# Transformer layer: two gated feed-forwards around a two-branch attention mixer

A Trainium2 kernel in Tile, and a series of changes to it. Each change is traced through the code, then its result is given.

The kernel runs one layer on 512 tokens, with `x` stored feature-major and each projection matmul split by `mm3` into three F32R products. `mixer` drives a generator, `stream`, that issues the projection matmuls (three "v" items, four "qk" items, then gates "g" and branch-B inputs "b") and weaves its steps between the attention phases `scores_a`, `values_a`, `rope_t` and `attn_b`. PE instructions stay in code order because of `tc.manual_schedule(engines={mybir.EngineType.PE})`; Tile orders the other engines, inserts the waits and hands out slots. Two PSUM pools split the eight banks: four "mm" slots for accumulators from `bank()` and four "aux" slots for scores, transposes and statistics. Weight chunks pass through three slots each of "wr", "wh" and "wl", fetched two ahead.

## The inputs

The reference program's inputs, by name, type and shape:

~~~text
x: float32 [1, 512, 1024]
ffn1_norm: float32 [1, 1024]
ffn1_w1: float32 [1, 1024, 2816]
ffn1_w3: float32 [1, 1024, 2816]
ffn1_w2: float32 [1, 2816, 1024]
mix_norm: float32 [1, 1024]
w_in: float32 [1, 1024, 8192]
b_gate: float32 [1, 2048]
q_norm: float32 [1, 128]
k_norm: float32 [1, 128]
rel_bias: float32 [32, 24]
w_branch_a: float32 [1, 512, 1024]
w_branch_b: float32 [1, 1024, 1024]
w_out: float32 [1, 1024, 1024]
ffn2_norm: float32 [1, 1024]
ffn2_w1: float32 [1, 1024, 2816]
ffn2_w3: float32 [1, 1024, 2816]
ffn2_w2: float32 [1, 2816, 1024]
final_norm: float32 [1024]
~~~

## The kernel

This version passes the check below.

~~~python
import math
from contextlib import ExitStack
import numpy as np
import concourse.bass as bass
import concourse.bacc as bacc
import concourse.tile as tile
from concourse import mybir
from concourse.bass_utils import run_bass_kernel_spmd
F32 = mybir.dt.float32
F32R = mybir.dt.float32r
AF = mybir.ActivationFunctionType
ALU = mybir.AluOpType
PSUM = bass.MemoryType.PSUM
DRAM = bass.MemoryType.DRAM
AHEAD = 2
GAP_X = 23
GAP_V = 4
GAP_S = 2
GAP_B = 1
LAG = 1
T = 512
D = 1024
NK = 8
FF = 2816
NF = 22
EPS = 1e-6
GRID_W = 64
N_BUCKETS = 32
MAX_DISTANCE = 1024
NEG = -1e30
V0, V1, V2 = 383, 255, 255
NV = V0 + V1 + V2
HD_A = 64
HD_B = 128
G_FFN1, G_MIX, G_FFN2, G_FIN, G_BG = 0, 8, 16, 24, 32
GP = 896
NP = GP + 1024
def tile_at(li):
    if li < 4:
        return 256 * li, (256 if li < 3 else 128), (0 if li < 3 else 64)
    return GP + 256 * (li - 4), 256, 256
def f32(t):
    return t.bitcast(F32)
class Layer:
    def __init__(self, ctx, tc, a):
        self.tc, self.nc, self.a = tc, tc.nc, a
        ctx.enter_context(tc.manual_schedule(engines={mybir.EngineType.PE}))
        pool = lambda n, **k: ctx.enter_context(tc.tile_pool(name=n, **k))
        self.dram = pool("dram", bufs=1, space=DRAM)
        self.cst = pool("cst", bufs=1)
        self.wp = pool("wp", bufs=3)
        self.tmp = pool("tmp", bufs=4)
        self.psm = pool("psm", bufs=4, space=PSUM)
        self.psa = pool("psa", bufs=4, space=PSUM)
        nc = self.nc
        c = self.cst
        self.x = [c.tile([128, T], F32, name=f"x{d}") for d in range(NK)]
        self.par = c.tile([128, 48], F32, name="par")
        nc.scalar.dma_start(self.par, a["par"])
        self.ident = c.tile([128, 128], F32, name="ident")
        self.ones = c.tile([128, 1], F32, name="ones")
        nc.vector.memset(self.ones, 1.0)
        self.mhalf = c.tile([128, 4], F32, name="mhalf")
        nc.vector.memset(self.mhalf, -0.5)
        nc.scalar.activation(self.ones, self.ones, AF.Copy)
        self.r = c.tile([128, 8], F32, name="r")
        self.R = c.tile([128, T], F32, name="R")
        self.acc = c.tile([128, T], F32, name="acc")
        self.open_h()
        self.gate_d = self.dram.tile([16, 128, T], F32, name="gate_d")
        self.items = ([("v", g) for g in range(3)] + [("qk", h) for h in range(4)] + [("g", j) for j in range(6)]
                      + [("b", 0), ("g", 6), ("g", 7), ("b", 1), ("b", 2)] + [("g", j) for j in range(8, 16)])
        span = {"v": ("wav", 4), "qk": ("waq", 6), "g": ("wg", 1), "b": ("wb", 4)}
        self.order = [("w13a", i) for i in range(2 * NF)] + [("w2a", i) for i in range(NF)]
        for kind, n in self.items:
            name, m = span[kind]
            self.order += [(name, m * n + i) for i in range(m)]
        self.order += [("wab", i) for i in range(12)] + [("wo", i) for i in range(8)]
        self.order += [("w13b", i) for i in range(2 * NF)] + [("w2b", i) for i in range(NF)]
        self.ready, self.used = [], 0
    def open_h(self):
        self.hctx = ExitStack()
        hp = self.hctx.enter_context(self.tc.tile_pool(name="hp", bufs=1, side="right", reuse_waits="tile"))
        self.hH = [hp.tile([128, T], F32R, name=f"hH{d}") for d in range(NK)]
        self.hL = [hp.tile([128, T], F32R, name=f"hL{d}") for d in range(NK)]
    def split(self, dst_pool, src, shape, tagH, tagL):
        nc = self.nc
        H = dst_pool.tile(shape, F32R, tag=tagH, name=tagH)
        L = dst_pool.tile(shape, F32R, tag=tagL, name=tagL)
        nc.scalar.copy(H, src)
        nc.vector.tensor_sub(L, src, f32(H))
        return H, L
    def prefetch(self):
        name, n = self.order[len(self.ready)]
        raw = self.wp.tile([128, 1024], F32, tag="wr", name="wr")
        self.nc.sync.dma_start(raw, self.a[name][n])
        self.ready.append(self.split(self.wp, raw, [128, 1024], "wh", "wl"))
    def weights(self, name, n):
        assert self.order[self.used] == (name, n), (self.order[self.used], name, n)
        while len(self.ready) < min(len(self.order), self.used + 1 + AHEAD):
            self.prefetch()
        self.used += 1
        return self.ready[self.used - 1]
    def mm3(self, out, lH, lL, rH, rL, start, stop):
        mm = self.nc.tensor.matmul
        mm(out, lH, rH, start=start, stop=False)
        mm(out, lH, rL, start=False, stop=False)
        mm(out, lL, rH, start=False, stop=stop)
    def bank(self):
        return self.psm.tile([128, T], F32, tag="mm", name="mm")
    def aux(self, name):
        return self.psa.tile([128, T], F32, tag="aux", name=name)
    def feat(self, name, n, done):
        ps = self.bank()
        H, L = self.weights(name, n)
        for k in range(NK):
            s = slice(128 * k, 128 * k + 128)
            self.mm3(ps, H[:, s], L[:, s], self.hH[k], self.hL[k], k == 0, k == NK - 1)
            if k == NK - 1:
                done(ps)
            yield
    def pair(self, name, done):
        ws = [self.weights(name, c) for c in range(2)]
        banks = [self.bank() for _ in ws]
        for k in range(NK):
            s = slice(128 * k, 128 * k + 128)
            for c, (H, L) in enumerate(ws):
                self.mm3(banks[c], H[:, s], L[:, s], self.hH[k], self.hL[k], k == 0, k == NK - 1)
                if k == NK - 1:
                    done[c](banks[c])
                yield
    def token(self, name, n, toks, done):
        banks = [self.bank() for _ in toks]
        for c in range(4):
            H, L = self.weights(name, n + c)
            for j, (b, tok) in enumerate(zip(banks, toks)):
                for kk in range(2):
                    k = 2 * c + kk
                    s = slice(512 * kk, 512 * kk + 512)
                    self.mm3(b, tok(self.hH[k]), tok(self.hL[k]), H[:, s], L[:, s], k == 0, k == NK - 1)
                    if k == NK - 1:
                        done(j, b)
                    yield
    def block(self, name, n):
        if n % 8 == 0:
            self.cur = self.weights(name, n // 8)
        s = slice(128 * (n % 8), 128 * (n % 8) + 128)
        return self.cur[0][:, s], self.cur[1][:, s]
    def blocks(self, name, rows):
        n = 0
        for pairs, done in rows:
            ps = self.bank()
            for k, pair in enumerate(pairs):
                self.mm3(ps, *self.block(name, n), *pair, k == 0, k == len(pairs) - 1)
                n += 1
            done(ps)
    @staticmethod
    def weave(main, fill):
        for n in main:
            for _ in range(n):
                next(fill, None)
    def norm_h(self, d, g):
        nc = self.nc
        gc = self.par[:, g + d:g + d + 1]
        nc.scalar.activation(self.hH[d], self.x[d], AF.Copy, scale=gc)
        nc.vector.scalar_tensor_tensor(self.hL[d], self.x[d], gc, f32(self.hH[d]), op0=ALU.mult, op1=ALU.subtract)
    def norm_sq(self, d):
        nc = self.nc
        if d == 0:
            nc.scalar.activation(self.acc, self.x[d], AF.Square)
        else:
            sq = self.tmp.tile([128, T], F32, tag="sq", name="sq", bufs=2)
            nc.scalar.activation(sq, self.x[d], AF.Square)
            eng = nc.vector if d >= NK - 2 else nc.gpsimd
            eng.tensor_add(self.acc, self.acc, sq)
    def rpow(self, dst, src, inv):
        nc = self.nc
        n = dst.shape[-1]
        ms = self.tmp.tile([128, 4], F32, tag="ms", name="ms")[:, :n]
        nc.vector.tensor_scalar(ms, src, inv, EPS, op0=ALU.mult, op1=ALU.add)
        nc.gpsimd.tensor_tensor(dst, ms, self.mhalf[:, :n], op=ALU.pow)
    def stat_r(self, parts=None, tiles=range(4)):
        ps = self.aux("stat")
        todo = [(src, i) for src in parts or [self.acc[:, :]] for i in tiles]
        for n, (src, i) in enumerate(todo):
            c = 128 * (i - tiles[0]) if src.shape[-1] < T else 128 * i
            self.nc.tensor.matmul(ps[:, i:i + 1], src[:, c:c + 128], self.ones, start=n == 0, stop=n == len(todo) - 1)
        s = slice(tiles[0], tiles[-1] + 1)
        self.rpow(self.r[:, s], ps[:, s], 1.0 / D)
    def stat_R(self, tiles=range(4)):
        nc = self.nc
        pr = self.aux("rb")
        for i in tiles:
            nc.tensor.transpose(pr[:, 128 * i:128 * i + 128], self.r[:, i:i + 1].to_broadcast([128, 128]), self.ident)
        s = slice(128 * tiles[0], 128 * tiles[-1] + 128)
        nc.scalar.copy(self.R[:, s], pr[:, s])
    def stat_p(self):
        nc = self.nc
        nc.vector.tensor_copy(self.Rp.rearrange("p (r m) -> p r m", r=4), self.R.rearrange("p (m r) -> p r m", r=4))
        pr = self.aux("rps")
        for r in range(4):
            nc.tensor.transpose(pr[:, r:r + 1], self.Rp[0:1, 128 * r:128 * r + 128], self.ident[0:1, 0:1])
        nc.vector.tensor_copy(self.r[:, 4:8], pr[:, 0:4])
    def ffn(self, s, gnext, hooks, out=None):
        nc, tc = self.nc, self.tc
        with tc.tile_pool(name="g", bufs=1, reuse_waits="tile") as gp:
            g, t = [], {}
            def done1(ps):
                t[1] = self.tmp.tile([128, T], F32, tag="t", name="t1")
                nc.vector.tensor_mul(t[1], ps, self.R)
                nc.scalar.activation(t[1], t[1], AF.Silu)
            def done3(ps):
                t3 = self.tmp.tile([128, T], F32, tag="t", name="t3")
                nc.vector.tensor_mul(t3, ps, self.R)
                self.pin = nc.gpsimd.tensor_mul(t3, t[1], t3)
                g.append(self.split(gp, t3, [128, T], f"gH{len(g)}", f"gL{len(g)}"))
            held = []
            def later(fn):
                return lambda ps: fn(ps) if held is None else held.append((fn, ps))
            def up():
                if s == "a":
                    yield from self.pair("w13a", (later(done1), later(done3)))
                for f in range(s == "a", NF):
                    yield from self.feat("w13" + s, 2 * f, later(done1))
                    yield from self.feat("w13" + s, 2 * f + 1, later(done3))
            def down(d, ps):
                nc.vector.scalar_tensor_tensor(self.x[d], ps, 0.5, self.x[d], op0=ALU.mult, op1=ALU.add)
                if out is None:
                    self.norm_h(d, gnext)
                    self.norm_sq(d)
                    return
                self.norm_sq(d)
                nc.scalar.activation(self.x[d], self.x[d], AF.Copy, scale=self.par[:, gnext + d:gnext + d + 1])
            for n, _ in enumerate(up()):
                if n in hooks:
                    hooks[n]()
                    if hooks[n] == self.stat_R:
                        for fn, ps in held:
                            fn(ps)
                        held = None
            rows = [(g, lambda ps, d=d: down(d, ps)) for d in range(NK)]
            if out is None:
                self.blocks("w2" + s, rows)
                return
            self.blocks("w2" + s, rows[:-1])
            d = NK - 1
            ws = [self.block("w2" + s, d * NF + f) for f in range(NF)]
            halves = []
            def tail(hf):
                cs = slice(256 * hf, 256 * hf + 256)
                tiles = range(2 * hf, 2 * hf + 2)
                self.stat_r([self.acc[:, :], halves[hf]], tiles)
                yield
                self.stat_R(tiles)
                for e in range(NK):
                    y = self.x[e][:, cs]
                    (nc.gpsimd if e in (1, 4) else nc.vector).tensor_mul(y, y, self.R[:, cs])
                    (nc.scalar if hf and e % 2 else nc.sync).dma_start(out[e][:, cs], y)
                yield
            first = None
            for hf in range(2):
                cs = slice(256 * hf, 256 * hf + 256)
                ps = self.bank()
                for f in range(NF):
                    self.mm3(ps[:, 0:256], *ws[f], g[f][0][:, cs], g[f][1][:, cs], f == 0, f == NF - 1)
                    if hf and f in (4, 11):
                        next(first)
                xs = self.x[d][:, cs]
                nc.vector.scalar_tensor_tensor(xs, ps[:, 0:256], 0.5, xs, op0=ALU.mult, op1=ALU.add)
                sq = self.tmp.tile([128, 256], F32, tag="sqh", name="sqh", bufs=2)
                nc.scalar.activation(sq, xs, AF.Square)
                nc.scalar.activation(xs, xs, AF.Copy, scale=self.par[:, gnext + d:gnext + d + 1])
                halves.append(sq)
                first = first or tail(0)
            for _ in tail(1):
                pass
    def bias_load(self, bp):
        nc = self.nc
        self.bt = {}
        for k, shape in (("rel_bias", [32, 24]), ("onehot", [32, NV]), ("vmask", [8, NV])):
            self.bt[k] = bp.tile(shape, F32, name=k)
            nc.sync.dma_start(self.bt[k], self.a[k])
        self.bt["v"] = bp.tile([8, NV], F32, name="v")
        self.zd = self.dram.tile([8, 128, NV], F32, name="zd")
        self.vd = self.dram.tile([8, NV], F32, name="vd")
    def bias_rows(self):
        nc = self.nc
        v, o = self.bt["v"], 0
        for g, n in enumerate((V0, V1, V2)):
            ps = self.aux("bps")
            nc.tensor.matmul(ps[:8, :n], self.bt["rel_bias"][:, 8 * g:8 * g + 8], self.bt["onehot"][:, o:o + n], start=True, stop=True)
            nc.vector.scalar_tensor_tensor(v[:, o:o + n], ps[:8, :n], 8.0, self.bt["vmask"][:, o:o + n], op0=ALU.mult, op1=ALU.add)
            o += n
        nc.gpsimd.dma_start(self.vd, v)
    def bias_spread(self, h):
        src = self.vd[h]
        with self.tc.issue_after(self.pin.ins):
            self.nc.gpsimd.dma_start(self.zd[h], bass.AP(tensor=src.tensor, offset=src.offset, ap=[[0, 128], [1, NV]]))
    def stream(self):
        nc = self.nc
        for kind, n in self.items:
            if kind == "v":
                toks = [(lambda t, r=r: t[:, r:T:4]) if n else (lambda t, r=r: t[:, 128 * r:128 * r + 128]) for r in range(4)]
                def done(j, b, g=n):
                    rc = self.r[:, j + (4 if g else 0):j + (5 if g else 1)]
                    if j % 2:
                        nc.vector.tensor_scalar(self.V[g][:, j, :], b, rc, None, op0=ALU.mult)
                    else:
                        nc.scalar.activation(self.V[g][:, j, :], b, AF.Copy, scale=rc)
                yield from self.token("wav", 4 * n, toks, done)
            elif kind == "qk":
                qk = {}
                for j, (part, g) in enumerate([(0, 0), (1, 0), (0, 1), (1, 1), (0, 2), (1, 2)]):
                    def done(ps, part=part, g=g):
                        t = self.ap.tile([128, T], F32, tag="qk", name="qk", bufs=10)
                        if g == 0:
                            nc.vector.tensor_mul(t, ps, self.R)
                        else:
                            nc.vector.tensor_mul(t.rearrange("p (r m) -> p r m", r=4),
                                                 ps.rearrange("p (m r) -> p r m", r=4),
                                                 self.Rp.rearrange("p (r m) -> p r m", r=4))
                        qk[part, g] = t
                    yield from self.feat("waq", 6 * n + j, done)
                self.qk[n] = qk
            elif kind == "g":
                def done(ps, j=n):
                    z = self.tmp.tile([128, T], F32, tag="t", name="z")
                    nc.vector.tensor_mul(z, ps, self.R)
                    nc.sync.dma_start(self.gate_d[j], z)
                yield from self.feat("wg", n, done)
            else:
                toks = [(lambda t, i=i: t[:, 128 * i:128 * i + 128]) for i in range(4)]
                yield from self.token("wb", 4 * n, toks, lambda i, b, grp=n: self.rope(grp, i, b))
            self.past.add((kind, n))
    def until(self, fill, item):
        while item not in self.past:
            next(fill)
    def scores_a(self, hp, res):
        nc, ap, qk = self.nc, self.ap, self.qk[hp]
        W = []
        for h in range(2):
            w = ap.tile([128, T], F32, tag="W", name="W", bufs=3)
            src = self.zd[2 * hp + h]
            nc.sync.dma_start(w[:, 0:256], bass.AP(tensor=src.tensor, offset=src.offset + 127, ap=[[NV - 1, 128], [1, 256]]))
            nc.sync.dma_start(w[:, 256:512].rearrange("p (a c) -> p a c", a=2),
                              bass.AP(tensor=src.tensor, offset=src.offset + V0 + 127, ap=[[NV - 1, 128], [V1, 2], [1, 128]]))
            W.append(w)
        P = [ap.tile([128, NP], F32, tag="P", name="P", bufs=2) for _ in range(2)]
        MX = ap.tile([128, 8, 2], F32, tag="MX", name="MX", bufs=2)
        SO = ap.tile([128, 2, 8, 4], F32, tag="SO", name="SO", bufs=2)
        for pair in range(4):
            banks = [self.aux("S") for _ in range(2)]
            heads = []
            for h in range(2):
                hs, ps, mv = slice(64 * h, 64 * h + 64), banks[h], []
                for u in range(2):
                    li = 2 * pair + u
                    n, o = tile_at(li)[1], 256 * u
                    if li < 3:
                        mv.append((ps[:, o:o + n], qk[0, 0][hs, 64 + 128 * li:192 + 128 * li],
                                   qk[1, 0][hs, 128 * li:128 * li + 256]))
                    elif li == 3:
                        mv += [(ps[64 * e:64 * e + 64, o:o + 128], qk[0, 0][hs, 448 * e:448 * e + 64],
                                qk[1, 0][hs, 384 * e:384 * e + 128]) for e in range(2)]
                    else:
                        c = slice(128 * (li - 4), 128 * (li - 4) + 128)
                        mv += [(ps[:, o + 128 * (g - 1):o + 128 * g], qk[0, g][hs, c], qk[1, g][hs, c]) for g in (1, 2)]
                heads.append(mv)
            for both in zip(*heads):
                for args in both:
                    nc.tensor.matmul(*args, start=True, stop=True)
            for h in range(2):
                for u in range(2):
                    li = 2 * pair + u
                    off, n, w0 = tile_at(li)
                    nc.vector.tensor_tensor_reduce(P[h][:, off:off + n], banks[h][:, 256 * u:256 * u + n], W[h][:, w0:w0 + n],
                                                   HD_A ** -0.5, -3e38, op0=ALU.add, op1=ALU.max,
                                                   accum_out=MX[:, li, h:h + 1])
            yield GAP_S
        for h in range(2):
            nc.vector.tensor_scalar(SO[:, 0, :, h], MX[:, :, h], -1.0, None, op0=ALU.mult)
            for li in range(8):
                off, n, _ = tile_at(li)
                sl = P[h][:, off:off + n]
                nc.scalar.activation(sl, sl, AF.Exp, bias=SO[:, 0, li, h:h + 1], scale=1.0,
                                     accum_out=SO[:, 0, li, 2 + h:3 + h])
        d0 = self.dram.tile([T, 4], F32, name=f"d0_{hp}")
        d1 = self.dram.tile([T, 4], F32, name=f"d1_{hp}")
        nview = lambda d: d[64:448].rearrange("(i p) s -> p i s", p=128)
        pview = lambda d: d.rearrange("(p r) s -> p r s", r=4)
        q = nc.sync
        q.dma_start(nview(d0), SO[:, 0, 0:3, :])
        for e in range(2):
            q.dma_start(d0[448 * e:448 * e + 64], SO[64 * e:64 * e + 64, 0, 3, :])
        q.dma_start(pview(d1), SO[:, 0, 4:8, :])
        q.dma_start(SO[:, 1, 4:8, :], pview(d0))
        q.dma_start(SO[:, 1, 0:3, :], nview(d1))
        for e in range(2):
            q.dma_start(SO[64 * e:64 * e + 64, 1, 3, :], d1[448 * e:448 * e + 64])
        MN = ap.tile([128, 8, 2], F32, tag="MN", name="MN", bufs=2)
        nc.vector.tensor_tensor(MN, SO[:, 0, :, 0:2], SO[:, 1, :, 0:2], op=ALU.min)
        E = ap.tile([128, 2, 8, 2], F32, tag="E", name="E", bufs=2)
        for s in range(2):
            nc.vector.tensor_sub(E[:, s], MN, SO[:, s, :, 0:2])
        nc.scalar.activation(E, E, AF.Exp)
        L = ap.tile([128, 2, 8, 2], F32, tag="L", name="L", bufs=2)
        nc.vector.tensor_mul(L, E, SO[:, :, :, 2:4])
        nc.vector.tensor_add(MN, L[:, 0], L[:, 1])
        nc.vector.reciprocal(MN, MN)
        F = ap.tile([128, 8, 2], F32, tag="F", name="F", bufs=2)
        nc.vector.tensor_mul(F, E[:, 0], MN)
        res += [P, F]
        yield GAP_X
    def values_a(self, hp, P, F):
        nc, ap, V = self.nc, self.ap, self.V
        po = self.bank()
        pend = []
        def flush():
            for both in zip(*pend.pop(0)):
                for oc, v, p, st, sp in both:
                    nc.tensor.matmul(oc, v, p, start=st, stop=sp)
        def scale(stage):
            for h in range(2):
                for li in (2 * stage, 2 * stage + 1):
                    off, n, _ = tile_at(li)
                    sl = P[h][:, off:off + n]
                    nc.vector.tensor_scalar(sl, sl, F[:, li, h:h + 1], None, op0=ALU.mult)
        scale(0)
        for stage in range(4):
            nb = 3 if stage == 1 else 4
            c0 = 512 * stage if stage < 2 else GP + 512 * (stage - 2)
            heads = []
            for h in range(2):
                ps = self.aux("T")
                pt = ap.tile([128, T], F32, tag="PT", name="PT", bufs=4)
                for b in range(nb):
                    nc.tensor.transpose(ps[:, 128 * b:128 * b + 128], P[h][:, c0 + 128 * b:c0 + 128 * b + 128], self.ident)
                cp = nc.scalar.copy if h else nc.vector.tensor_copy
                cp(pt[:, :128 * nb], ps[:, :128 * nb])
                fs = slice(128 * hp + 64 * h, 128 * hp + 64 * h + 64)
                out = po[64 * h:64 * h + 64]
                vt = lambda g, j: V[g][:, j, fs]
                pc = lambda b, n=128, o=0: pt[:, 128 * b + o:128 * b + o + n]
                qn = lambda i: out[:, 64 + 128 * i:192 + 128 * i]
                if stage == 0:
                    mv = [(qn(0), vt(0, 0), pc(0)), (qn(0), vt(0, 1), pc(1)), (qn(1), vt(0, 1), pc(2)), (qn(1), vt(0, 2), pc(3))]
                elif stage == 1:
                    mv = [(qn(2), vt(0, 2), pc(0)), (qn(2), vt(0, 3), pc(1)), (out[:, 0:64], vt(0, 0), pc(2, 64)),
                          (out[:, 448:512], vt(0, 3), pc(2, 64, 64))]
                else:
                    r0 = 2 * (stage - 2)
                    mv = [(out[:, r0 + u // 2:T:4], vt(1 + u % 2, r0 + u // 2), pc(u)) for u in range(4)]
                heads.append([(*m, stage == 0 and n == 0, stage == 3 and n == 3) for n, m in enumerate(mv)])
            pend.append(heads)
            if len(pend) > 1:
                flush()
            if stage < 3:
                scale(stage + 1)
            yield GAP_V
        flush()
        nc.scalar.copy(self.oH[hp], po)
        nc.vector.tensor_sub(self.oL[hp], po, f32(self.oH[hp]))
    def rope_tables(self, bp):
        nc, a = self.nc, self.a
        cs = bp.tile([128, 4, 2, 64], F32, name="cs")
        nc.sync.dma_start(cs, a["cs"])
        gq = bp.tile([128, 2, 2, 64], F32, name="gq")
        nc.sync.dma_start(gq, a["gqk"])
        self.tabs = []
        for w in range(2):
            GC = bp.tile([128, 4, 2, 64], F32, name=f"GC{w}")
            GS = bp.tile([128, 4, 2, 64], F32, name=f"GS{w}")
            for i in range(4):
                for half in range(2):
                    for dst, e in ((GC, 0), (GS, 1)):
                        nc.vector.scalar_tensor_tensor(dst[:, i, half], gq[:, w, half], 1.0 if w else HD_B ** -0.5, cs[:, i, e],
                                                       op0=ALU.mult, op1=ALU.mult)
            self.tabs.append((GC, GS))
        self.bp = bp
        self.roped = {}
    def rope(self, grp, i, b):
        nc, bp = self.nc, self.bp
        nh = 2 if grp == 0 else 4
        GC, GS = self.tabs[1 if grp == 0 else 0]
        rc = self.r[:, i:i + 1]
        w = 128 * nh
        xk = bp.tile([128, T], F32, tag="xk", name="xk", bufs=4)
        nc.scalar.activation(xk[:, :w], b[:, :w], AF.Copy, scale=rc)
        if grp == 0:
            nc.scalar.activation(self.vH[:, i, :], b[:, 256:512], AF.Copy, scale=rc)
            nc.vector.scalar_tensor_tensor(self.vL[:, i, :], b[:, 256:512], rc, f32(self.vH)[:, i, :], op0=ALU.mult, op1=ALU.subtract)
        sq = self.tmp.tile([128, T], F32, tag="sq", name="sqb", bufs=2)
        nc.scalar.activation(sq[:, :w], xk[:, :w], AF.Square)
        ss = self.tmp.tile([128, 4], F32, tag="ss", name="ss")
        nc.vector.tensor_reduce(ss[:, :nh], sq[:, :w].rearrange("p (h d) -> p h d", d=128), axis=mybir.AxisListType.X, op=ALU.add)
        rs = self.tmp.tile([128, 4], F32, tag="rs", name="rs")
        self.rpow(rs[:, :nh], ss[:, :nh], 1.0 / HD_B)
        x4 = xk[:, :w].rearrange("p (h e d) -> p h e d", h=nh, e=2)
        bc = lambda t: t[:, i].unsqueeze(1).to_broadcast([128, nh, 2, 64])
        xa = bp.tile([128, 4, 2, 64], F32, tag="xa", name="xa", bufs=2)[:, :nh]
        xb = bp.tile([128, 4, 2, 64], F32, tag="xb", name="xb", bufs=2)[:, :nh]
        nc.vector.tensor_mul(x4, x4, rs[:, :nh].unsqueeze(2).unsqueeze(3).to_broadcast([128, nh, 2, 64]))
        nc.vector.tensor_mul(xa, x4, bc(GC))
        nc.gpsimd.tensor_mul(xb, x4, bc(GS))
        nc.vector.tensor_sub(x4[:, :, 0], xa[:, :, 0], xb[:, :, 1])
        nc.vector.tensor_add(x4[:, :, 1], xb[:, :, 0], xa[:, :, 1])
        self.roped[grp, i] = xk
    def rope_t(self, grp, first, gap):
        nc = self.nc
        nh = 2 if grp == 0 else 4
        dH = self.kH if grp == 0 else self.qH[:, 4 * (grp - 1):4 * grp]
        dL = self.kL if grp == 0 else self.qL[:, 4 * (grp - 1):4 * grp]
        for i in range(4):
            yield gap if i else first
            xk = self.roped.pop((grp, i))
            w = 128 * nh
            pt = self.aux("Tq")
            for h in range(nh):
                nc.tensor.transpose(pt[:, 128 * h:128 * h + 128], xk[:, 128 * h:128 * h + 128], self.ident)
            pv = pt[:, :w].rearrange("p (h t) -> p h t", t=128)
            s = slice(128 * i, 128 * i + 128)
            nc.scalar.copy(dH[:, :, s], pv)
            nc.vector.tensor_sub(dL[:, :, s], pv, f32(dH)[:, :, s])
    def attn_b(self, pp):
        nc = self.nc
        qH, qL, kH, kL, vH, vL = self.qH, self.qL, self.kH, self.kL, self.vH, self.vL
        P, po, pend = {}, {}, []
        def score(h, i):
            ps = self.aux("Sb")
            s = slice(128 * i, 128 * i + 128)
            self.mm3(ps, qH[:, h, s], qL[:, h, s], kH[:, h // 4, :], kL[:, h // 4, :], True, True)
            nm = pp.tile([128, 1], F32, tag="nm", name="nm", bufs=4)
            nc.vector.tensor_reduce(nm, ps, axis=mybir.AxisListType.X, op=ALU.max, negate=True)
            p = pp.tile([128, T], F32, tag="P", name="Pb", bufs=8 + LAG)
            lq = pp.tile([128, 1], F32, tag="lq", name="lq", bufs=4)
            nc.scalar.activation(p, ps, AF.Exp, bias=nm, scale=1.0, accum_out=lq)
            nc.vector.reciprocal(lq, lq)
            nc.vector.tensor_scalar(p, p, lq, None, op0=ALU.mult)
            P[h, i] = p
        def flip(h, k):
            pt = self.aux("Tb")
            for j in range(4):
                nc.tensor.transpose(pt[:, 128 * j:128 * j + 128], P[h, j][:, 128 * k:128 * k + 128], self.ident)
            H, L = self.split(pp, pt, [128, T], "PTH", "PTL")
            fs = slice(128 * (h // 4), 128 * (h // 4) + 128)
            pend.append((h, k, vH[:, k, fs], vL[:, k, fs], H, L, k == 0, k == 3))
        def value():
            h, k, *args = pend.pop(0)
            if k == 0:
                po[h] = self.bank()
            self.mm3(po[h], *args)
            if k == 3:
                nc.scalar.copy(qH[:, h, :], po[h])
                nc.vector.tensor_sub(qL[:, h, :], po[h], f32(qH)[:, h, :])
        for s in range(37 + LAG):
            if s < 32:
                score(s // 4, s % 4)
            t = s - 4 - LAG
            if 0 <= t < 32:
                flip(t // 4, t % 4)
            if pend and t > 0:
                value()
            yield GAP_B
        assert not pend
    def mixer(self):
        nc, tc = self.nc, self.tc
        self.past, self.qk = set(), {}
        fill = self.stream()
        with tc.tile_pool(name="oA", bufs=1, reuse_waits="tile") as oa:
            self.oH = [oa.tile([128, T], F32R, name=f"oH{h}") for h in range(4)]
            self.oL = [oa.tile([128, T], F32R, name=f"oL{h}") for h in range(4)]
            with tc.tile_pool(name="A", bufs=1, reuse_waits="tile") as ap:
                self.ap = ap
                self.Rp = ap.tile([128, T], F32, name="Rp")
                self.V = [ap.tile([128, 4, 512], F32, name=f"V{g}") for g in range(3)]
                for n, fn in ((7, self.stat_r), (5, self.stat_R), (5, self.stat_p)):
                    for _ in range(n):
                        next(fill)
                    fn()
                for hp in range(4):
                    self.until(fill, ("qk", hp))
                    res = []
                    self.weave(self.scores_a(hp, res), fill)
                    self.weave(self.values_a(hp, *res), fill)
            self.until(fill, ("g", 5))
            with tc.tile_pool(name="B", bufs=1, reuse_waits="tile") as bp:
                self.qH = bp.tile([128, 8, T], F32R, name="qH")
                self.qL = bp.tile([128, 8, T], F32R, name="qL")
                with tc.tile_pool(name="KV", bufs=1, reuse_waits="tile") as kv:
                    self.kH = kv.tile([128, 2, T], F32R, name="kH")
                    self.kL = kv.tile([128, 2, T], F32R, name="kL")
                    self.vH = kv.tile([128, 4, 256], F32R, name="vH")
                    self.vL = kv.tile([128, 4, 256], F32R, name="vL")
                    with tc.tile_pool(name="Bp", bufs=1, reuse_waits="tile") as b2:
                        self.rope_tables(b2)
                        self.until(fill, ("b", 0))
                        self.weave(self.rope_t(0, 4, 4), fill)
                        self.until(fill, ("b", 1))
                        self.weave(self.rope_t(1, 6, 6), fill)
                        self.until(fill, ("b", 2))
                        self.weave(self.rope_t(2, 6, 6), fill)
                    with tc.tile_pool(name="Ba", bufs=2, reuse_waits="tile") as pp:
                        self.weave(self.attn_b(pp), fill)
                for _ in fill:
                    pass
                self.hctx.close()
                with tc.tile_pool(name="M", bufs=1, reuse_waits="tile") as mp:
                    mH = [mp.tile([128, T], F32R, name=f"mH{d}") for d in range(NK)]
                    mL = [mp.tile([128, T], F32R, name=f"mL{d}") for d in range(NK)]
                    m = {}
                    def gate(j):
                        z = mp.tile([128, T], F32, tag="z", name="zg", bufs=4)
                        nc.sync.dma_start(z, self.gate_d[j])
                        nc.scalar.activation(z, z, AF.Sigmoid, bias=self.par[:, G_BG + j:G_BG + j + 1])
                        return z
                    def done_a(d, ps):
                        m[d] = mp.tile([128, T], F32, tag="ma", name="ma", bufs=2)
                        nc.vector.tensor_mul(m[d], ps, gate(d))
                    def done_b(d, ps):
                        z = gate(NK + d)
                        nc.vector.tensor_mul(z, ps, z)
                        nc.vector.tensor_add(z, z, m[d])
                        nc.scalar.copy(mH[d], z)
                        nc.vector.tensor_sub(mL[d], z, f32(mH[d]))
                    def done_o(d, ps):
                        nc.vector.tensor_add(self.x[d], self.x[d], ps)
                        self.norm_h(d, G_FFN2)
                        self.norm_sq(d)
                    oa_p = list(zip(self.oH, self.oL))
                    ob_p = [(self.qH[:, k, :], self.qL[:, k, :]) for k in range(8)]
                    rows = []
                    for d in range(NK):
                        rows += [(oa_p, lambda ps, d=d: done_a(d, ps)), (ob_p, lambda ps, d=d: done_b(d, ps))]
                    self.blocks("wab", rows)
                    self.open_h()
                    mm = list(zip(mH, mL))
                    self.blocks("wo", [(mm, lambda ps, d=d: done_o(d, ps)) for d in range(NK)])
    def layer(self, out):
        nc, tc = self.nc, self.tc
        raws = [self.wp.tile([128, 1024], F32, tag="wr", name="wr") for _ in range(2)]
        self.ready = [tuple(self.wp.tile([128, 1024], F32R, tag=t, name=t) for t in ("wh", "wl")) for _ in range(2)]
        for d in range(NK):
            nc.sync.dma_start(self.x[d], self.a["x"][d])
            if d % 2 == 0:
                s = slice(128 * d, 128 * d + 256)
                for c in range(2):
                    nc.sync.dma_start(raws[c][:, s], self.a["w13a"][c][:, s])
            self.norm_h(d, G_FFN1)
            if d % 2 == 0:
                for raw, (H, L) in zip(raws, self.ready):
                    nc.scalar.copy(H[:, s], raw[:, s])
                    nc.vector.tensor_sub(L[:, s], raw[:, s], f32(H)[:, s])
        nc.sync.dma_start(self.ident, self.a["ident"])
        def squares():
            for d in range(NK):
                self.norm_sq(d)
        with tc.tile_pool(name="bt", bufs=1, side="right") as bp:
            hooks = {8: squares, 22: self.stat_r, 26: self.stat_R, 40: lambda: self.bias_load(bp), 60: self.bias_rows}
            for h in range(8):
                hooks[80 + 16 * h] = lambda h=h: self.bias_spread(h)
            self.ffn("a", G_MIX, hooks)
        self.mixer()
        self.ffn("b", G_FIN, {7: self.stat_r, 12: self.stat_R}, out)
        self.hctx.close()
def t5_bucket(rel):
    n = N_BUCKETS // 2
    e = n // 2
    ab = np.abs(rel)
    af = np.maximum(ab, 1).astype(np.float32)
    large = e + (np.log(af / e) / math.log(MAX_DISTANCE / e) * (n - e)).astype(np.int32)
    large = np.minimum(large, n - 1)
    return np.where(rel > 0, n, 0) + np.where(ab < e, ab, large)
def constants():
    d0 = np.arange(V0) - 191
    d1 = np.arange(V1) - 127
    d2 = np.arange(V2) - 127
    rel = np.concatenate([d0, 4 * d1, 4 * d2])
    ok = np.concatenate([np.abs(d0) <= 64, np.abs(d1) <= 64, d2 % 4 == 0])
    onehot = (np.arange(N_BUCKETS)[:, None] == t5_bucket(rel)[None, :]).astype(np.float32)
    vmask = np.broadcast_to(np.where(ok, 0.0, 8.0 * NEG).astype(np.float32), (8, NV))
    t = np.arange(T)
    freq = (10000.0 ** (-np.arange(32) / 32)).astype(np.float32)
    ang = np.concatenate([(t // GRID_W).astype(np.float32)[:, None] * freq,
                          (t % GRID_W).astype(np.float32)[:, None] * freq], axis=-1).astype(np.float64)
    cs = np.stack([np.cos(ang), np.sin(ang)], axis=1).astype(np.float32)
    cs = cs.reshape(4, 128, 2, 64).transpose(1, 0, 2, 3)
    return {"onehot": onehot, "vmask": vmask, "cs": cs, "ident": np.eye(128, dtype=np.float32)}
def feat_chunks(w):
    k, n = w.shape
    return w.reshape(k // 128, 128, n // 128, 128).transpose(2, 1, 0, 3).reshape(n // 128, 128, k)
def block_chunks(w):
    k, n = w.shape
    b = w.reshape(k // 128, 128, n // 128, 128).transpose(2, 0, 1, 3).reshape(-1, 8, 128, 128)
    return b.transpose(0, 2, 1, 3).reshape(-1, 128, 1024)
def token_chunks(w):
    k, n = w.shape
    return w.reshape(4, 2, 128, n // 512, 512).transpose(3, 0, 2, 1, 4).reshape(-1, 128, 1024)
def arrange(inp):
    p = {k: np.asarray(v) for k, v in inp.items()}
    out = constants()
    out["x"] = p["x"][0].T.reshape(NK, 128, T)
    col = lambda v: v.reshape(-1, 128).T
    par = np.concatenate([col(p["ffn1_norm"][0]), col(p["mix_norm"][0]), col(p["ffn2_norm"][0]),
                          col(p["final_norm"]), col(p["b_gate"][0])], axis=1)
    out["par"] = par
    out["rel_bias"] = p["rel_bias"]
    half = np.concatenate([np.arange(0, 128, 2), np.arange(1, 128, 2)])
    gqk = np.stack([p["q_norm"][0][half], p["k_norm"][0][half]]).reshape(1, 2, 2, 64)
    out["gqk"] = np.broadcast_to(gqk, (128, 2, 2, 64))
    for s, n in (("a", 1), ("b", 2)):
        w1 = feat_chunks(p[f"ffn{n}_w1"][0])
        w3 = feat_chunks(p[f"ffn{n}_w3"][0])
        out["w13" + s] = np.stack([w1, w3], axis=1).reshape(2 * NF, 128, 1024)
        out["w2" + s] = block_chunks(p[f"ffn{n}_w2"][0])
    w = p["w_in"][0]
    wa = w[:, :4608].reshape(D, 3, 3, 512)
    qk = wa[:, 0:2].reshape(D, 2, 3, 4, 128).transpose(0, 3, 2, 1, 4).reshape(D, 24 * 128)
    out["waq"] = feat_chunks(qk)
    out["wav"] = token_chunks(wa[:, 2].reshape(D, 1536))
    wq = w[:, 4608:5632].reshape(D, 8, 128)[:, :, half].reshape(D, 1024)
    wk = w[:, 5632:5888].reshape(D, 2, 128)[:, :, half].reshape(D, 256)
    out["wb"] = token_chunks(np.concatenate([wk, w[:, 5888:6144], wq], axis=1))
    out["wg"] = feat_chunks(w[:, 6144:])
    out["wab"] = block_chunks(np.concatenate([p["w_branch_a"][0], p["w_branch_b"][0]], axis=0))
    out["wo"] = block_chunks(p["w_out"][0])
    return {k: np.ascontiguousarray(v) for k, v in out.items()}
def emit(tc, aps, out):
    with ExitStack() as ctx:
        Layer(ctx, tc, aps).layer(out)
def kernel(**inputs):
    arrays = arrange(inputs)
    nc = bacc.Bacc("TRN2", target_bir_lowering=False, num_devices=1)
    aps = {k: nc.dram_tensor(f"in_{k}", v.shape, mybir.dt.from_np(v.dtype), kind="ExternalInput").ap()
           for k, v in arrays.items()}
    out = nc.dram_tensor("out_y", (NK, 128, T), F32, kind="ExternalOutput").ap()
    with tile.TileContext(nc) as tc:
        emit(tc, aps, out)
    res = run_bass_kernel_spmd(nc, [{f"in_{k}": v for k, v in arrays.items()}], core_ids=[0])
    y = np.asarray(res.results[0]["out_y"]).reshape(D, T).T
    return np.ascontiguousarray(y)[None]
~~~

## The check

Each version is built for the chip and then run in the instruction-level simulator with its race detector on. The run must end, and the outputs must be finite and agree with the reference within bounds. A version can fail by a data race (a PSUM bank conflict among them), a semaphore race, a deadlock, NaN or inf, wrong values, a read of memory that it has not written, or a refusal by the build. The simulator fills memory that was never written with NaN and refuses most reads of bytes that still belong to an earlier tile. Tile gives a tile its slot at its first write; tiles of one tag take their slots in the order in which the code first writes them, while other ready work may be reordered; a deadlock over slots is found when the kernel is built.

## Change 1, to the kernel above

~~~diff
--- before.py
+++ after.py
@@ -345,7 +345,7 @@
             nc.sync.dma_start(w[:, 256:512].rearrange("p (a c) -> p a c", a=2),
                               bass.AP(tensor=src.tensor, offset=src.offset + V0 + 127, ap=[[NV - 1, 128], [V1, 2], [1, 128]]))
             W.append(w)
-        P = [ap.tile([128, NP], F32, tag="P", name="P", bufs=2) for _ in range(2)]
+        P = [ap.tile([128, NP], F32, tag="P", name="P", bufs=4) for _ in range(2)]
         MX = ap.tile([128, 8, 2], F32, tag="MX", name="MX", bufs=2)
         SO = ap.tile([128, 2, 8, 4], F32, tag="SO", name="SO", bufs=2)
         for pair in range(4):
~~~

The change raises the slot count of tag "P" in pool "A" from two to four, so that the probability tiles of two head pairs can hold slots together. Two things are to be checked: whether pool "A" with four [128, NP] slots fits in SBUF beside the other pools open at that time, and whether each P slot is reused only after `values_a` has finished transposing its earlier tile.

Pool "A" holds `Rp` (2 KiB per partition), three `V` tiles of 8 KiB, ten "qk" slots, three "W" slots and four "PT" slots of 2 KiB each, and 1.375 KiB for MX, SO, MN, E, L and F. One [128, NP] tile with NP = 1920 takes 7.5 KiB. Two P slots make 76.375 KiB, and four make 91.375 KiB.

Open beside it are "cst" with about 20.8 KiB (eight `x` tiles, `R`, `acc`, `ident`, `par`), "wp" with nine slots of 4 KiB, "tmp" with about 14.4 KiB, "hp" with 32 KiB and "oA" with 16 KiB. They sum to about 119.2 KiB. The Trainium skill's SBUF page gives about 208 KiB usable per partition on trn2, so about 88.8 KiB remain. Pool "A" is more than 2 KiB too large.

The slot order itself is sound: with four slots a pair's P follows the tiles of two pairs earlier, whose transposes are already issued. The pool that should hold these slots cannot be placed.

Verdict: the build refuses it.

Result: the version was refused by the build.

~~~text
ValueError: Not enough space for pool "A" with 91.375 kb per partition, max_allocated=0 in MemoryType.SB. There was 88.6875 kb per partition left
  Pool allocated at kernel.py:572
  line 737, in kernel: emit(tc, aps, out)
  line 728, in emit: with ExitStack() as ctx:
~~~

## Change 2, to the kernel above

~~~diff
--- before.py
+++ after.py
@@ -13,7 +13,7 @@
 PSUM = bass.MemoryType.PSUM
 DRAM = bass.MemoryType.DRAM
 AHEAD = 2
-GAP_X = 23
+GAP_X = 28
 GAP_V = 4
 GAP_S = 2
 GAP_B = 1
@@ -312,7 +312,7 @@
                 qk = {}
                 for j, (part, g) in enumerate([(0, 0), (1, 0), (0, 1), (1, 1), (0, 2), (1, 2)]):
                     def done(ps, part=part, g=g):
-                        t = self.ap.tile([128, T], F32, tag="qk", name="qk", bufs=10)
+                        t = self.ap.tile([128, T], F32, tag="qk", name="qk", bufs=9)
                         if g == 0:
                             nc.vector.tensor_mul(t, ps, self.R)
                         else:
@@ -339,13 +339,13 @@
         nc, ap, qk = self.nc, self.ap, self.qk[hp]
         W = []
         for h in range(2):
-            w = ap.tile([128, T], F32, tag="W", name="W", bufs=3)
+            w = ap.tile([128, T], F32, tag="W", name="W", bufs=2)
             src = self.zd[2 * hp + h]
             nc.sync.dma_start(w[:, 0:256], bass.AP(tensor=src.tensor, offset=src.offset + 127, ap=[[NV - 1, 128], [1, 256]]))
             nc.sync.dma_start(w[:, 256:512].rearrange("p (a c) -> p a c", a=2),
                               bass.AP(tensor=src.tensor, offset=src.offset + V0 + 127, ap=[[NV - 1, 128], [V1, 2], [1, 128]]))
             W.append(w)
-        P = [ap.tile([128, NP], F32, tag="P", name="P", bufs=2) for _ in range(2)]
+        P = [ap.tile([128, NP], F32, tag="P", name="P", bufs=4) for _ in range(2)]
         MX = ap.tile([128, 8, 2], F32, tag="MX", name="MX", bufs=2)
         SO = ap.tile([128, 2, 8, 4], F32, tag="SO", name="SO", bufs=2)
         for pair in range(4):
@@ -410,7 +410,6 @@
         F = ap.tile([128, 8, 2], F32, tag="F", name="F", bufs=2)
         nc.vector.tensor_mul(F, E[:, 0], MN)
         res += [P, F]
-        yield GAP_X
     def values_a(self, hp, P, F):
         nc, ap, V = self.nc, self.ap, self.V
         po = self.bank()
@@ -577,11 +576,17 @@
                     for _ in range(n):
                         next(fill)
                     fn()
+                held = None
                 for hp in range(4):
                     self.until(fill, ("qk", hp))
                     res = []
                     self.weave(self.scores_a(hp, res), fill)
-                    self.weave(self.values_a(hp, *res), fill)
+                    if held:
+                        self.weave(self.values_a(hp - 1, *held), fill)
+                    held = res
+                for _ in range(GAP_X):
+                    next(fill)
+                self.weave(self.values_a(3, *held), fill)
             self.until(fill, ("g", 5))
             with tc.tile_pool(name="B", bufs=1, reuse_waits="tile") as bp:
                 self.qH = bp.tile([128, 8, T], F32R, name="qH")
~~~

The change runs `values_a` of each head pair after the next pair's `scores_a`, with four P slots, nine qk slots, two W slots and 28 fill steps before the last `values_a`. Two things are to be checked: whether pool "A" fits in SBUF, and whether `po` and the "mm" banks of the fill running beside the last `values_a` can all get slots in PE order.

Pool "A" now counts `Rp` 2 KiB, `V` 24, nine "qk" slots 18, two "W" slots 4, four P slots 30, "PT" 8 and 1.375 for small tiles: 87.375 KiB. The other open pools take about 119.2 of 208 KiB, so it fits.

Count fill steps from the start of `stream`. A "v" or "b" item takes 32, a "qk" item 48, a "g" item 8, so `("b", 0)` begins at step 337. `until` for head pair 3 stops at 289, `scores_a` adds 8 and `values_a(2, ...)` adds 16: 313. With `GAP_X` at 28 the fill reaches 341, where `token` is writing its third bank.

Stage 0 of the last `values_a` yields four more steps, and step 343 opens the fourth bank. All four "mm" slots are taken. The first `flush()` then writes `po`, which needs a fifth. The earliest of the four banks closes at step 362, whose matmuls stand behind that `flush()` on the in-order PE. `po` waits for banks whose last matmuls wait for `po`: a deadlock.

Verdict: it deadlocks.

Result: the version deadlocked.

~~~text
DeadlockException: Deadlock detected!
Tile wh_4810 (needed by I-4812, InstTensorCopy from kernel.py::90) is waiting for a slot of tag 'wh' (without tag= or offset=, a tile's tag is its name) of pool 'wp' (bufs=3); all of that tag's slots are held by wh_4640, wh_4677, wh_4730.
Tile mm_4696 (needed by I-4749, InstMatmult from kernel.py::420) is waiting for a slot of tag 'mm' (without tag= or offset=, a tile's tag is its name) of pool 'psm' (bufs=4); all of that tag's slots are held by mm_4671, mm_4672, mm_4673, mm_4674.
Tile wr_5072 (needed by I-5073, InstDMACopy from kernel.py::96) is waiting for a slot of tag 'wr' (without tag= or offset=, a tile's tag is its name) of pool 'wp' (bufs=3); all of that tag's slots are held by wr_4808, wr_4926, wr_5033.
[cut]
~~~

## Change 3, to the kernel above

~~~diff
--- before.py
+++ after.py
@@ -13,7 +13,7 @@
 PSUM = bass.MemoryType.PSUM
 DRAM = bass.MemoryType.DRAM
 AHEAD = 2
-GAP_X = 23
+GAP_X = 8
 GAP_V = 4
 GAP_S = 2
 GAP_B = 1
@@ -312,7 +312,7 @@
                 qk = {}
                 for j, (part, g) in enumerate([(0, 0), (1, 0), (0, 1), (1, 1), (0, 2), (1, 2)]):
                     def done(ps, part=part, g=g):
-                        t = self.ap.tile([128, T], F32, tag="qk", name="qk", bufs=10)
+                        t = self.ap.tile([128, T], F32, tag="qk", name="qk", bufs=9)
                         if g == 0:
                             nc.vector.tensor_mul(t, ps, self.R)
                         else:
@@ -339,13 +339,13 @@
         nc, ap, qk = self.nc, self.ap, self.qk[hp]
         W = []
         for h in range(2):
-            w = ap.tile([128, T], F32, tag="W", name="W", bufs=3)
+            w = ap.tile([128, T], F32, tag="W", name="W", bufs=2)
             src = self.zd[2 * hp + h]
             nc.sync.dma_start(w[:, 0:256], bass.AP(tensor=src.tensor, offset=src.offset + 127, ap=[[NV - 1, 128], [1, 256]]))
             nc.sync.dma_start(w[:, 256:512].rearrange("p (a c) -> p a c", a=2),
                               bass.AP(tensor=src.tensor, offset=src.offset + V0 + 127, ap=[[NV - 1, 128], [V1, 2], [1, 128]]))
             W.append(w)
-        P = [ap.tile([128, NP], F32, tag="P", name="P", bufs=2) for _ in range(2)]
+        P = [ap.tile([128, NP], F32, tag="P", name="P", bufs=4) for _ in range(2)]
         MX = ap.tile([128, 8, 2], F32, tag="MX", name="MX", bufs=2)
         SO = ap.tile([128, 2, 8, 4], F32, tag="SO", name="SO", bufs=2)
         for pair in range(4):
@@ -577,6 +577,7 @@
                     for _ in range(n):
                         next(fill)
                     fn()
+                held = None
                 for hp in range(4):
                     self.until(fill, ("qk", hp))
                     res = []
~~~

The change cuts `GAP_X` to 8, gives tag "P" four slots, "qk" nine and "W" two, and adds an unused `held = None` to `mixer`. Two things are to be checked: whether pool "A" at these counts fits in SBUF beside the other open pools, and whether nine qk slots cover a head pair's six tiles plus those the fill writes before `scores_a` releases any.

The tiles of pool "A" sum to `Rp` 2 KiB, `V` 24, nine "qk" slots 18, two "W" slots 4, four P slots of 7.5 KiB 30, "PT" 8 and small tiles 1.375: 87.375 KiB per partition. "cst", "wp", "tmp", "hp" and "oA" take about 119.2 of the 208 KiB that the Trainium skill's SBUF page calls usable, leaving about 88.8. The pool fits.

A pair has six qk tiles. `until` runs one step past the item, and `scores_a` yields `GAP_S` = 2 after each of four pairs of tiles. The next item's first `feat` calls `done` on its eighth step, which falls in the yield after the fourth pair's matmuls. So no new qk tile is written until every score matmul reading the old six has been issued. Nine slots suffice, and each reuse waits only on earlier work.

`GAP_X` = 8 moves `values_a` of pair 3 to fill steps 306 to 321, all inside "g" items, so `po` meets no four-bank `token`. W refills wait on earlier reductions, and `held` is never read.

Verdict: it passes the check.

Result: the version passed the check.

## Change 4, on top of change 3

~~~diff
--- before.py
+++ after.py
@@ -410,7 +410,6 @@
         F = ap.tile([128, 8, 2], F32, tag="F", name="F", bufs=2)
         nc.vector.tensor_mul(F, E[:, 0], MN)
         res += [P, F]
-        yield GAP_X
     def values_a(self, hp, P, F):
         nc, ap, V = self.nc, self.ap, self.V
         po = self.bank()
@@ -582,7 +581,12 @@
                     self.until(fill, ("qk", hp))
                     res = []
                     self.weave(self.scores_a(hp, res), fill)
-                    self.weave(self.values_a(hp, *res), fill)
+                    if held:
+                        self.weave(self.values_a(hp - 1, *held), fill)
+                    held = res
+                for _ in range(GAP_X):
+                    next(fill)
+                self.weave(self.values_a(3, *held), fill)
             self.until(fill, ("g", 5))
             with tc.tile_pool(name="B", bufs=1, reuse_waits="tile") as bp:
                 self.qH = bp.tile([128, 8, T], F32R, name="qH")
~~~

The change defers each `values_a` until after the next head pair's `scores_a`, and takes `GAP_X` fill steps in `mixer` before the last one. Two things are to be checked: whether the P and F slots keep one pair's tiles intact while the next pair's are written, and whether `po` of the last `values_a` and the fill's "mm" banks never need more than four slots together.

Tag "P" has four slots and each pair writes two tiles. Pair hp + 1 writes its tiles while pair hp still holds two, which makes four. Pair hp + 2 needs the slots of pair hp, and `values_a(hp, ...)` with its 15 transposes per tile is issued before `scores_a` of pair hp + 2. F has two slots and the same order: `scale` reads the old F before the third is written. Every slot wait therefore points at work earlier in the code.

Count fill steps: "v" and "b" items take 32, "qk" 48, "g" 8, so `("b", 0)` starts at 337. `until` for pair 3 ends at 289, `scores_a` adds 8, `values_a(2, ...)` 16 and `GAP_X` 8, giving 321. The last `values_a` takes steps 322 to 337. Up to 336 these are gates, one bank at a time, evacuated by `tensor_mul(z, ps, self.R)`. Only step 337 opens a `token` bank.

After it comes the closing `flush()`, then `po` is copied to `oH` and `oL`. The other three banks open later, so no "mm" write waits on later PE work.

Verdict: it passes the check.

Result: the version passed the check.

## Change 5, on top of change 4

~~~diff
--- before.py
+++ after.py
@@ -312,7 +312,7 @@
                 qk = {}
                 for j, (part, g) in enumerate([(0, 0), (1, 0), (0, 1), (1, 1), (0, 2), (1, 2)]):
                     def done(ps, part=part, g=g):
-                        t = self.ap.tile([128, T], F32, tag="qk", name="qk", bufs=9)
+                        t = self.ap.tile([128, T], F32, tag="qk", name="qk", bufs=10)
                         if g == 0:
                             nc.vector.tensor_mul(t, ps, self.R)
                         else:
@@ -339,7 +339,7 @@
         nc, ap, qk = self.nc, self.ap, self.qk[hp]
         W = []
         for h in range(2):
-            w = ap.tile([128, T], F32, tag="W", name="W", bufs=2)
+            w = ap.tile([128, T], F32, tag="W", name="W", bufs=3)
             src = self.zd[2 * hp + h]
             nc.sync.dma_start(w[:, 0:256], bass.AP(tensor=src.tensor, offset=src.offset + 127, ap=[[NV - 1, 128], [1, 256]]))
             nc.sync.dma_start(w[:, 256:512].rearrange("p (a c) -> p a c", a=2),
~~~

The change raises the slot counts of two tags in pool "A", "qk" from nine to ten and "W" from two to three. Two things are to be checked: whether the enlarged pool "A" fits in SBUF beside the constant, weight, temporary, "hp" and "oA" pools, and whether each W slot is refilled from `zd` only after the `tensor_tensor_reduce` instructions reading its earlier tile have finished.

In the version it starts from, pool "A" sums to 87.375 KiB per partition: `Rp` 2, three `V` tiles 24, nine "qk" slots 18, two "W" slots 4, four P slots of 7.5 KiB 30, four "PT" slots 8, and 1.375 for MX, SO, MN, E, L and F. A qk slot and a W slot are each [128, T] in F32, which is 2 KiB. One more of each makes 91.375 KiB.

The pools open at that point are "cst" with about 20.8 KiB, "wp" 36, "tmp" about 14.4, "hp" 32 and "oA" 16, together about 119.2 KiB. The Trainium skill's SBUF page leaves about 208 of 224 KiB usable after the descriptor scratch. About 88.8 KiB remain, which is less than 91.375.

The W reuse holds: with three slots a new W tile takes the slot of one three tiles earlier, whose `tensor_tensor_reduce` readers are earlier in the code, and Tile releases the slot only after all its accessors. The size alone decides, and pool "A" cannot be allocated.

Verdict: the build refuses it.

Result: the version was refused by the build.

~~~text
ValueError: Not enough space for pool "A" with 91.375 kb per partition, max_allocated=0 in MemoryType.SB. There was 88.6875 kb per partition left
  Pool allocated at kernel.py:571
  line 742, in kernel: emit(tc, aps, out)
  line 733, in emit: with ExitStack() as ctx:
~~~

## Change 6, on top of change 4

~~~diff
--- before.py
+++ after.py
@@ -13,7 +13,7 @@
 PSUM = bass.MemoryType.PSUM
 DRAM = bass.MemoryType.DRAM
 AHEAD = 2
-GAP_X = 8
+GAP_X = 28
 GAP_V = 4
 GAP_S = 2
 GAP_B = 1
@@ -339,13 +339,13 @@
         nc, ap, qk = self.nc, self.ap, self.qk[hp]
         W = []
         for h in range(2):
-            w = ap.tile([128, T], F32, tag="W", name="W", bufs=2)
+            w = ap.tile([128, T], F32, tag="W", name="W", bufs=3)
             src = self.zd[2 * hp + h]
             nc.sync.dma_start(w[:, 0:256], bass.AP(tensor=src.tensor, offset=src.offset + 127, ap=[[NV - 1, 128], [1, 256]]))
             nc.sync.dma_start(w[:, 256:512].rearrange("p (a c) -> p a c", a=2),
                               bass.AP(tensor=src.tensor, offset=src.offset + V0 + 127, ap=[[NV - 1, 128], [V1, 2], [1, 128]]))
             W.append(w)
-        P = [ap.tile([128, NP], F32, tag="P", name="P", bufs=4) for _ in range(2)]
+        P = [ap.tile([128, NP], F32, tag="P", name="P", bufs=2) for _ in range(2)]
         MX = ap.tile([128, 8, 2], F32, tag="MX", name="MX", bufs=2)
         SO = ap.tile([128, 2, 8, 4], F32, tag="SO", name="SO", bufs=2)
         for pair in range(4):
~~~

The change lowers tag "P" from four slots to two, raises "W" from two to three and sets `GAP_X` to 28, keeping the deferred `values_a`. Two things are to be checked: whether `scores_a` can get its P slots while the previous pair's P still awaits `values_a`, and whether `po` of the last `values_a` and the fill's "mm" banks get slots in PE order.

Head pair 0 writes two P tiles, filling both slots. Their last readers are the transposes in `values_a(0, ...)`, which `mixer` now issues after `scores_a` of pair 1. In that `scores_a`, each of the four loop trips takes two "aux" banks named "S", and the only reader of a bank is `tensor_tensor_reduce`, which writes P.

The first trip's reduction needs a P slot and finds both held. Its two banks stay occupied, the second trip takes the other two "aux" slots, and the third trip's score matmul finds none. PE keeps code order, so it stops there, ahead of the transposes of `values_a(0, ...)`. P waits for the transposes, they wait behind the matmul, the matmul waits for a bank, and the bank waits for P: a deadlock. A third W slot changes nothing in this circle.

`GAP_X` = 28 is a second fault. It advances the fill to step 341, so the four banks of `("b", 0)` fill tag "mm" before the last `values_a` writes `po`. PE stops at pair 1 and never gets that far.

Verdict: it deadlocks.

Result: the version deadlocked.

~~~text
DeadlockException: Deadlock detected!
Tile W_3872 (needed by I-3873, InstDMACopy from kernel.py::344) is waiting for a slot of tag 'W' (without tag= or offset=, a tile's tag is its name) of pool 'A' (bufs=3); all of that tag's slots are held by W_3466, W_3469, W_3869.
Tile wh_3552 (needed by I-3554, InstTensorCopy from kernel.py::90) is waiting for a slot of tag 'wh' (without tag= or offset=, a tile's tag is its name) of pool 'wp' (bufs=3); all of that tag's slots are held by wh_3393, wh_3426, wh_3459.
Tile P_3472 (needed by I-3482, InstCustomDveAnt from kernel.py::376) is waiting for a slot of tag 'P' (without tag= or offset=, a tile's tag is its name) of pool 'A' (bufs=2); all of that tag's slots are held by P_3174, P_3175.
[cut]
~~~

## Change 7, on top of change 4

~~~diff
--- before.py
+++ after.py
@@ -13,7 +13,7 @@
 PSUM = bass.MemoryType.PSUM
 DRAM = bass.MemoryType.DRAM
 AHEAD = 2
-GAP_X = 8
+GAP_X = 23
 GAP_V = 4
 GAP_S = 2
 GAP_B = 1
~~~

The change raises `GAP_X` from 8 to 23, so that `mixer` advances the fill fifteen more steps before the last `values_a`. Two things are to be checked: whether `po` and the "mm" banks of the fill items reached during that `values_a` fit in four slots in PE order, and whether the fill stops before a `rope` call that needs `tabs` and `vH`.

Fill steps count 32 for a "v" or "b" item, 48 for "qk" and 8 for "g", so `("g", 5)` ends at step 336 and `("b", 0)` starts at 337. `until` for pair 3 ends at 289, `scores_a` adds 8, `values_a(2, ...)` 16 and `GAP_X` 23: the fill stands at 336 when the last `values_a` begins.

Its stage 0 yields steps 337 to 340, in which `token` opens its first two banks, two steps each. Stage 1 calls `flush()`, and `po` takes the third "mm" slot. The next yield opens the third bank at step 341, filling tag "mm", and step 343 needs a slot for the fourth bank. The three open banks close only at steps 362, 364 and 366, and `po` closes at the `flush()` after stage 3. All of these lie behind step 343 on PE, which keeps code order. The matmul of step 343 waits for slots that only later PE work releases, so the build deadlocks.

The second place holds: `rope` is first called at step 362, while this `values_a` covers only steps 337 to 352.

Verdict: it deadlocks.

Result: the version deadlocked.

~~~text
DeadlockException: Deadlock detected!
Tile wh_4780 (needed by I-4782, InstTensorCopy from kernel.py::90) is waiting for a slot of tag 'wh' (without tag= or offset=, a tile's tag is its name) of pool 'wp' (bufs=3); all of that tag's slots are held by wh_4606, wh_4640, wh_4700.
Tile wr_5033 (needed by I-5034, InstDMACopy from kernel.py::96) is waiting for a slot of tag 'wr' (without tag= or offset=, a tile's tag is its name) of pool 'wp' (bufs=3); all of that tag's slots are held by wr_4778, wr_4896, wr_4926.
Tile mm_4697 (needed by I-4746, InstMatmult from kernel.py::106) is waiting for a slot of tag 'mm' (without tag= or offset=, a tile's tag is its name) of pool 'psm' (bufs=4); all of that tag's slots are held by mm_4671, mm_4694, mm_4695, mm_4696.
[cut]
~~~

## Change 8, on top of change 4

~~~diff
--- before.py
+++ after.py
@@ -345,7 +345,7 @@
             nc.sync.dma_start(w[:, 256:512].rearrange("p (a c) -> p a c", a=2),
                               bass.AP(tensor=src.tensor, offset=src.offset + V0 + 127, ap=[[NV - 1, 128], [V1, 2], [1, 128]]))
             W.append(w)
-        P = [ap.tile([128, NP], F32, tag="P", name="P", bufs=4) for _ in range(2)]
+        P = [ap.tile([128, NP], F32, tag="P", name="P", bufs=2) for _ in range(2)]
         MX = ap.tile([128, 8, 2], F32, tag="MX", name="MX", bufs=2)
         SO = ap.tile([128, 2, 8, 4], F32, tag="SO", name="SO", bufs=2)
         for pair in range(4):
~~~

The change lowers tag "P" in pool "A" from four slots to two, while each `values_a` still follows the next head pair's `scores_a`. Two things are to be checked: whether the P tiles of a new pair can get slots before the previous pair's `values_a` is issued, and whether the four "aux" banks shared by `scores_a` and `values_a` are released without waiting on later PE work.

Each `scores_a` writes two P tiles, so pair 0 fills both slots. `values_a(0, ...)` reads them with 15 transposes per tile, and `mixer` issues it only after `scores_a` of pair 1. That `scores_a` first writes its P tiles with `tensor_tensor_reduce` in its first loop trip. At that point both slots belong to pair 0, and their release lies further on in the code.

Tag "aux" has four slots. Each trip takes two through `banks = [self.aux("S") for _ in range(2)]`, and only the reductions read them. The first trip's two banks wait on the P slot, and so do those of the second trip, since their reductions write the same P tiles. The third trip's score matmul needs a fifth "aux" slot.

PE follows code order under `manual_schedule`, so it halts at that matmul. The transposes that would free pair 0's P come after it. The reduction waits for P, P for the transposes, the transposes for the matmul, and the matmul for a bank that the reduction must read: a closed circle.

Verdict: it deadlocks.

Result: the version deadlocked.

~~~text
DeadlockException: Deadlock detected!
Tile W_3869 (needed by I-3870, InstDMACopy from kernel.py::344) is waiting for a slot of tag 'W' (without tag= or offset=, a tile's tag is its name) of pool 'A' (bufs=2); all of that tag's slots are held by W_3466, W_3469.
Tile wh_3552 (needed by I-3554, InstTensorCopy from kernel.py::90) is waiting for a slot of tag 'wh' (without tag= or offset=, a tile's tag is its name) of pool 'wp' (bufs=3); all of that tag's slots are held by wh_3393, wh_3426, wh_3459.
Tile P_3472 (needed by I-3482, InstCustomDveAnt from kernel.py::376) is waiting for a slot of tag 'P' (without tag= or offset=, a tile's tag is its name) of pool 'A' (bufs=2); all of that tag's slots are held by P_3174, P_3175.
[cut]
~~~
